# Start of the first FFN: PSUM placement of the early x transposes and timing of the first RMS statistics

A Trainium2 kernel in Tile, reviewed for correctness before it was run.

## The reference

~~~python
import jax
import jax.numpy as jnp
from jax import lax
import numpy as np
D_MODEL = 1024
BATCH = 1
SEQ = 256
DEPTH = 2
HEAD_DIM = 64
D_FF = 2816
RMS_EPS = 1e-6
Q_BLOCK = 128
NEG_INF = -1e30
LRU_WIDTH = 768
LRU_BLOCKS = 6
LRU_BLOCK_W = LRU_WIDTH // LRU_BLOCKS
CONV_WIDTH = 4
LRU_C = 8.0
NSA_HEADS = 12
NSA_KV_HEADS = 3
NSA_GROUP = NSA_HEADS // NSA_KV_HEADS
NSA_Q_W = NSA_HEADS * HEAD_DIM
NSA_KV_W = NSA_KV_HEADS * HEAD_DIM
CMP_BLOCK = 32
CMP_STRIDE = 16
CMP_HIDDEN = 256
SEL_BLOCK = 64
SEL_TOPN = 16
WIN = 512
FORCE_SCORE = 1e9
DIL_GROUPS = ((128, 1), (512, 4), (2048, 16))
DIL_HEADS_PER_GROUP = 4
DIL_HEADS = DIL_HEADS_PER_GROUP * len(DIL_GROUPS)
DIL_W = DIL_HEADS * HEAD_DIM
DIL_OUT_W = DIL_HEADS_PER_GROUP * HEAD_DIM
DIL_PAD = max(w for w, _ in DIL_GROUPS)
IN_SPLITS = (LRU_WIDTH, LRU_WIDTH,
             NSA_Q_W,
             NSA_KV_W, NSA_KV_W,
             NSA_KV_W, NSA_KV_W,
             NSA_KV_W, NSA_KV_W,
             NSA_HEADS * 3,
             DIL_W, DIL_W, DIL_W,
             D_MODEL, D_MODEL, D_MODEL)
IN_WIDTH = sum(IN_SPLITS)
IN_OFFSETS = tuple(int(o) for o in np.cumsum(IN_SPLITS)[:-1])
kernel_name = 'hybrid_rglru_nsa_dilated_macaron'
def rms_norm(x, g):
    xf = x.astype(jnp.float32)
    y = xf * lax.rsqrt(jnp.mean(xf * xf, axis=-1, keepdims=True) + RMS_EPS)
    return (y * g.astype(jnp.float32)).astype(x.dtype)
def swiglu(x, w1, w3, w2):
    return (jax.nn.silu(x @ w1) * (x @ w3)) @ w2
def masked_softmax(s, mask):
    s = jnp.where(mask, s, NEG_INF)
    m = jnp.max(s, axis=-1, keepdims=True)
    e = jnp.where(mask, jnp.exp(s - m), 0.0)
    den = jnp.maximum(jnp.sum(e, axis=-1, keepdims=True), 1e-30)
    return e / den, m + jnp.log(den)
def causal_conv(x, w, b):
    S_ = x.shape[1]
    xp = jnp.pad(x, ((0, 0), (CONV_WIDTH - 1, 0), (0, 0)))
    out = b
    for j in range(CONV_WIDTH):
        out = out + w[j] * xp[:, j:j + S_]
    return out
def rg_lru(x, w_a, b_a, w_i, b_i, lam):
    B_, S_, _ = x.shape
    xf = x.astype(jnp.float32)
    xb = xf.reshape(B_, S_, LRU_BLOCKS, LRU_BLOCK_W)
    r = jax.nn.sigmoid(jnp.einsum('bshi,hij->bshj', xb, w_a.astype(jnp.float32)).reshape(B_, S_, LRU_WIDTH) + b_a)
    i = jax.nn.sigmoid(jnp.einsum('bshi,hij->bshj', xb, w_i.astype(jnp.float32)).reshape(B_, S_, LRU_WIDTH) + b_i)
    log_a = -LRU_C * r * jax.nn.softplus(-lam.astype(jnp.float32))
    a = jnp.exp(log_a)
    u = jnp.sqrt(-jnp.expm1(2.0 * log_a)) * (i * xf)
    def combine(c1, c2):
        a1, b1 = c1
        a2, b2 = c2
        return a1 * a2, a2 * b1 + b2
    _, h = lax.associative_scan(combine, (a, u), axis=1)
    return h.astype(x.dtype)
def nsa_attention(q, k_cmp, v_cmp, k_slc, v_slc, k_win, v_win, gate_logits,
                  cmp_pos_k, cmp_pos_v, cmp_k_w1, cmp_k_w2, cmp_v_w1, cmp_v_w2):
    B_, S_ = q.shape[0], q.shape[1]
    scale = HEAD_DIM ** -0.5
    q = q.reshape(B_, S_, NSA_KV_HEADS, NSA_GROUP, HEAD_DIM)
    gates = jax.nn.sigmoid(gate_logits.astype(jnp.float32)).reshape(B_, S_, NSA_KV_HEADS, NSA_GROUP, 3)
    def to_heads(t):
        return t.reshape(B_, S_, NSA_KV_HEADS, HEAD_DIM)
    n_cmp = (S_ - CMP_BLOCK) // CMP_STRIDE + 1
    cmp_idx = np.arange(n_cmp)[:, None] * CMP_STRIDE + np.arange(CMP_BLOCK)[None, :]
    def compress(kv, pos, w1, w2):
        blocks = to_heads(kv)[:, cmp_idx] + pos[None, None, :, None, :]
        blocks = jnp.transpose(blocks, (0, 1, 3, 2, 4)).reshape(B_, n_cmp, NSA_KV_HEADS, CMP_BLOCK * HEAD_DIM)
        return jax.nn.gelu(blocks @ w1) @ w2
    kc = compress(k_cmp, cmp_pos_k, cmp_k_w1, cmp_k_w2)
    vc = compress(v_cmp, cmp_pos_v, cmp_v_w1, cmp_v_w2)
    cmp_end = jnp.asarray(np.arange(n_cmp) * CMP_STRIDE + CMP_BLOCK - 1, jnp.int32)
    n_sel = S_ // SEL_BLOCK
    n_top = min(SEL_TOPN, n_sel)
    sel_of_cmp = jax.nn.one_hot(jnp.asarray(np.arange(n_cmp) * CMP_STRIDE // SEL_BLOCK, jnp.int32),
                                n_sel, dtype=jnp.float32)
    sel_blk = jnp.arange(n_sel, dtype=jnp.int32)
    ks_t = jnp.transpose(to_heads(k_slc), (0, 2, 1, 3))
    vs_t = jnp.transpose(to_heads(v_slc), (0, 2, 1, 3))
    gather_rows = jax.vmap(jax.vmap(lambda src, idx: src[idx]))
    kw_p = jnp.pad(to_heads(k_win), ((0, 0), (WIN, 0), (0, 0), (0, 0)))
    vw_p = jnp.pad(to_heads(v_win), ((0, 0), (WIN, 0), (0, 0), (0, 0)))
    def block(qb):
        start = qb * Q_BLOCK
        t = start + jnp.arange(Q_BLOCK, dtype=jnp.int32)
        qq = lax.dynamic_slice_in_dim(q, start, Q_BLOCK, axis=1)
        gg = lax.dynamic_slice_in_dim(gates, start, Q_BLOCK, axis=1)
        s_c = jnp.einsum('bqkgd,bckd->bkgqc', qq, kc).astype(jnp.float32) * scale
        p_c, _ = masked_softmax(s_c, cmp_end[None, :] <= t[:, None])
        o_c = jnp.einsum('bkgqc,bckd->bqkgd', p_c.astype(vc.dtype), vc)
        imp = jnp.einsum('bkgqc,cn->bkqn', p_c, sel_of_cmp)
        cur = (t // SEL_BLOCK)[:, None]
        imp = jnp.where((sel_blk[None, :] == cur) | (sel_blk[None, :] == 0), FORCE_SCORE,
                        jnp.where(sel_blk[None, :] > cur, -1.0, imp))
        _, top = lax.top_k(imp, n_top)
        n_keys = n_top * SEL_BLOCK
        kpos = (top[..., None] * SEL_BLOCK + jnp.arange(SEL_BLOCK, dtype=jnp.int32)).reshape(
            B_, NSA_KV_HEADS, Q_BLOCK * n_keys)
        k_sel = gather_rows(ks_t, kpos).reshape(B_, NSA_KV_HEADS, Q_BLOCK, n_keys, HEAD_DIM)
        v_sel = gather_rows(vs_t, kpos).reshape(B_, NSA_KV_HEADS, Q_BLOCK, n_keys, HEAD_DIM)
        kpos = kpos.reshape(B_, NSA_KV_HEADS, 1, Q_BLOCK, n_keys)
        s_s = jnp.einsum('bqkgd,bkqnd->bkgqn', qq, k_sel).astype(jnp.float32) * scale
        p_s, _ = masked_softmax(s_s, kpos <= t[:, None])
        o_s = jnp.einsum('bkgqn,bkqnd->bqkgd', p_s.astype(v_sel.dtype), v_sel)
        k_w = lax.dynamic_slice_in_dim(kw_p, start, WIN + Q_BLOCK, axis=1)
        v_w = lax.dynamic_slice_in_dim(vw_p, start, WIN + Q_BLOCK, axis=1)
        wpos = start - WIN + jnp.arange(WIN + Q_BLOCK, dtype=jnp.int32)
        dist = t[:, None] - wpos[None, :]
        s_w = jnp.einsum('bqkgd,bskd->bkgqs', qq, k_w).astype(jnp.float32) * scale
        p_w, _ = masked_softmax(s_w, (dist >= 0) & (dist < WIN) & (wpos[None, :] >= 0))
        o_w = jnp.einsum('bkgqs,bskd->bqkgd', p_w.astype(v_w.dtype), v_w)
        o = gg[..., 0:1] * o_c + gg[..., 1:2] * o_s + gg[..., 2:3] * o_w
        return o.reshape(B_, Q_BLOCK, NSA_Q_W).astype(q.dtype)
    out = lax.map(block, jnp.arange(S_ // Q_BLOCK, dtype=jnp.int32))
    return jnp.transpose(out, (1, 0, 2, 3)).reshape(B_, S_, NSA_Q_W)
def dilated_attention(q, k, v):
    B_, S_ = q.shape[0], q.shape[1]
    scale = HEAD_DIM ** -0.5
    n_grp = len(DIL_GROUPS)
    shp = (B_, S_, n_grp, DIL_HEADS_PER_GROUP, HEAD_DIM)
    q = q.reshape(shp)
    pad = ((0, 0), (DIL_PAD, 0), (0, 0), (0, 0), (0, 0))
    k_p = jnp.pad(k.reshape(shp), pad)
    v_p = jnp.pad(v.reshape(shp), pad)
    def block(qb):
        start = qb * Q_BLOCK
        t = start + jnp.arange(Q_BLOCK, dtype=jnp.int32)
        qq = lax.dynamic_slice_in_dim(q, start, Q_BLOCK, axis=1)
        outs, lses = [], []
        for gi, (window, dil) in enumerate(DIL_GROUPS):
            n_keys = window // dil + 1
            kpos = t[:, None] - dil * jnp.arange(n_keys, dtype=jnp.int32)[None, :]
            idx = (kpos + DIL_PAD).reshape(-1)
            kg = jnp.take(k_p[:, :, gi], idx, axis=1).reshape(B_, Q_BLOCK, n_keys, DIL_HEADS_PER_GROUP, HEAD_DIM)
            vg = jnp.take(v_p[:, :, gi], idx, axis=1).reshape(B_, Q_BLOCK, n_keys, DIL_HEADS_PER_GROUP, HEAD_DIM)
            s = jnp.einsum('bqhd,bqnhd->bhqn', qq[:, :, gi], kg).astype(jnp.float32) * scale
            p, lse = masked_softmax(s, kpos >= 0)
            outs.append(jnp.einsum('bhqn,bqnhd->bqhd', p.astype(vg.dtype), vg))
            lses.append(jnp.transpose(lse[..., 0], (0, 2, 1)))
        wts = jax.nn.softmax(jnp.stack(lses, axis=-1), axis=-1)
        o = jnp.sum(jnp.stack(outs, axis=-1) * wts[:, :, :, None, :], axis=-1)
        return o.reshape(B_, Q_BLOCK, DIL_OUT_W).astype(q.dtype)
    out = lax.map(block, jnp.arange(S_ // Q_BLOCK, dtype=jnp.int32))
    return jnp.transpose(out, (1, 0, 2, 3)).reshape(B_, S_, DIL_OUT_W)
def hybrid_mixer(h, w_in, conv_w, conv_b, lru_wa, lru_ba, lru_wi, lru_bi, lru_lambda,
                 cmp_pos_k, cmp_pos_v, cmp_k_w1, cmp_k_w2, cmp_v_w1, cmp_v_w2,
                 w_up_a, w_up_b, w_up_c, w_out):
    (a_x, a_gate, b_q, b_kc, b_vc, b_ks, b_vs, b_kw, b_vw, b_gate,
     c_q, c_k, c_v, m_a, m_b, m_c) = jnp.split(h @ w_in, list(IN_OFFSETS), axis=-1)
    y_a = rg_lru(causal_conv(a_x, conv_w, conv_b), lru_wa, lru_ba, lru_wi, lru_bi, lru_lambda)
    y_a = (y_a * jax.nn.gelu(a_gate)) @ w_up_a
    y_b = nsa_attention(b_q, b_kc, b_vc, b_ks, b_vs, b_kw, b_vw, b_gate,
                        cmp_pos_k, cmp_pos_v, cmp_k_w1, cmp_k_w2, cmp_v_w1, cmp_v_w2) @ w_up_b
    y_c = dilated_attention(c_q, c_k, c_v) @ w_up_c
    merged = jax.nn.sigmoid(m_a) * y_a + jax.nn.sigmoid(m_b) * y_b + jax.nn.sigmoid(m_c) * y_c
    return merged @ w_out
def _normal(key, shape, scale):
    return jax.random.normal(key, shape, jnp.float32) * scale
def setup_inputs(seed: int = 0) -> dict:
    key = jax.random.key(seed)
    k = jax.random.split(key, 32)
    L = DEPTH
    a_lo, a_hi = 0.9 ** (1.0 / LRU_C), 0.999 ** (1.0 / LRU_C)
    a0 = jax.random.uniform(k[13], (L, LRU_WIDTH), jnp.float32, a_lo, a_hi)
    flat = CMP_BLOCK * HEAD_DIM
    return {
        'x': _normal(k[0], (BATCH, SEQ, D_MODEL), 1.0),
        'ffn1_norm': 1.0 + _normal(k[1], (L, D_MODEL), 0.01),
        'ffn1_w1': _normal(k[2], (L, D_MODEL, D_FF), D_MODEL ** -0.5),
        'ffn1_w3': _normal(k[3], (L, D_MODEL, D_FF), D_MODEL ** -0.5),
        'ffn1_w2': _normal(k[4], (L, D_FF, D_MODEL), D_FF ** -0.5),
        'mix_norm': 1.0 + _normal(k[5], (L, D_MODEL), 0.01),
        'w_in': _normal(k[6], (L, D_MODEL, IN_WIDTH), D_MODEL ** -0.5),
        'conv_w': _normal(k[7], (L, CONV_WIDTH, LRU_WIDTH), CONV_WIDTH ** -0.5),
        'conv_b': _normal(k[8], (L, LRU_WIDTH), 0.01),
        'lru_wa': _normal(k[9], (L, LRU_BLOCKS, LRU_BLOCK_W, LRU_BLOCK_W), LRU_BLOCK_W ** -0.5),
        'lru_ba': _normal(k[10], (L, LRU_WIDTH), 0.01),
        'lru_wi': _normal(k[11], (L, LRU_BLOCKS, LRU_BLOCK_W, LRU_BLOCK_W), LRU_BLOCK_W ** -0.5),
        'lru_bi': _normal(k[12], (L, LRU_WIDTH), 0.01),
        'lru_lambda': jnp.log(a0) - jnp.log1p(-a0),
        'cmp_pos_k': _normal(k[14], (L, CMP_BLOCK, HEAD_DIM), 0.1),
        'cmp_pos_v': _normal(k[15], (L, CMP_BLOCK, HEAD_DIM), 0.1),
        'cmp_k_w1': _normal(k[16], (L, flat, CMP_HIDDEN), flat ** -0.5),
        'cmp_k_w2': _normal(k[17], (L, CMP_HIDDEN, HEAD_DIM), CMP_HIDDEN ** -0.5),
        'cmp_v_w1': _normal(k[18], (L, flat, CMP_HIDDEN), flat ** -0.5),
        'cmp_v_w2': _normal(k[19], (L, CMP_HIDDEN, HEAD_DIM), CMP_HIDDEN ** -0.5),
        'w_up_a': _normal(k[20], (L, LRU_WIDTH, D_MODEL), LRU_WIDTH ** -0.5),
        'w_up_b': _normal(k[21], (L, NSA_Q_W, D_MODEL), NSA_Q_W ** -0.5),
        'w_up_c': _normal(k[22], (L, DIL_OUT_W, D_MODEL), DIL_OUT_W ** -0.5),
        'w_out': _normal(k[23], (L, D_MODEL, D_MODEL), D_MODEL ** -0.5),
        'ffn2_norm': 1.0 + _normal(k[24], (L, D_MODEL), 0.01),
        'ffn2_w1': _normal(k[25], (L, D_MODEL, D_FF), D_MODEL ** -0.5),
        'ffn2_w3': _normal(k[26], (L, D_MODEL, D_FF), D_MODEL ** -0.5),
        'ffn2_w2': _normal(k[27], (L, D_FF, D_MODEL), D_FF ** -0.5),
        'final_norm': 1.0 + _normal(k[28], (D_MODEL,), 0.01),
    }
def reference(x, ffn1_norm, ffn1_w1, ffn1_w3, ffn1_w2, mix_norm, w_in, conv_w, conv_b,
              lru_wa, lru_ba, lru_wi, lru_bi, lru_lambda, cmp_pos_k, cmp_pos_v,
              cmp_k_w1, cmp_k_w2, cmp_v_w1, cmp_v_w2, w_up_a, w_up_b, w_up_c, w_out,
              ffn2_norm, ffn2_w1, ffn2_w3, ffn2_w2, final_norm):
    for l in range(DEPTH):
        x = x + 0.5 * swiglu(rms_norm(x, ffn1_norm[l]), ffn1_w1[l], ffn1_w3[l], ffn1_w2[l])
        x = x + hybrid_mixer(rms_norm(x, mix_norm[l]), w_in[l], conv_w[l], conv_b[l],
                             lru_wa[l], lru_ba[l], lru_wi[l], lru_bi[l], lru_lambda[l],
                             cmp_pos_k[l], cmp_pos_v[l], cmp_k_w1[l], cmp_k_w2[l],
                             cmp_v_w1[l], cmp_v_w2[l], w_up_a[l], w_up_b[l], w_up_c[l], w_out[l])
        x = x + 0.5 * swiglu(rms_norm(x, ffn2_norm[l]), ffn2_w1[l], ffn2_w3[l], ffn2_w2[l])
    return rms_norm(x, final_norm)
_drawn_inputs = setup_inputs
def setup_inputs(seed=0):
    import zlib
    import numpy as np
    out = dict(_drawn_inputs(seed))
    spreads = {}
    factors = {'ffn1_norm': 8.0,
     'mix_norm': 8.0,
     'conv_b': 8.07,
     'lru_ba': 31.514,
     'lru_bi': 27.687,
     'cmp_pos_k': 8.0,
     'ffn2_norm': 59.818,
     'final_norm': 165.864,
     'cmp_pos_v': 30.785}
    for name, (base, spread) in spreads.items():
        noise = np.random.default_rng([zlib.crc32(name.encode()), seed]).standard_normal(out[name].shape)
        drawn = base * np.exp(spread * noise) if base else spread * noise
        out[name] = jnp.asarray(drawn.astype(out[name].dtype))
    for name, factor in factors.items():
        out[name] = (out[name] * factor).astype(out[name].dtype)
    return out
~~~

## The kernel before

This version passed the check below.

Parts that the change does not touch are left out, as marked.

~~~python
from collections import deque
from contextlib import ExitStack
from functools import partial
import numpy as np
import concourse.bass as bass
import concourse.tile as tile
from concourse import bacc, mybir
from concourse._compat import with_exitstack
F32 = mybir.dt.float32
F32R = mybir.dt.float32r
BF16 = mybir.dt.bfloat16
AF = mybir.ActivationFunctionType
OP = mybir.AluOpType
AX = mybir.AxisListType
D = 1024
S = 256
L = 2
FF = 2816
EPS = 1e-6
SCALE = 0.125
BIG = -1e30
DELAY = 3
UPS = (("a", 0), ("a", 1), ("b", 0), ("c", 0), ("b", 1), ("c", 1))
SHARE = {"a": 0.0, "k": 1.3, "q": 1.1, "v": 1.1, "d": 1.5, "m": 1.4, "u": 1.2}
LOOK = 2
GELU_C = 0.7978845608028654
GELU_S = 0.044715 ** 0.5
HEADS = (0, 4, 1, 5, 2, 6, 3, 7, 8, 9, 10, 11)
# ... lines 29 to 33 left out
CHUNKS = {
# ... lines 35 to 43 left out
BY_CHANNEL = {n for n in CHUNKS if n[0] in "akq" or n in ("d0", "d1", "d2", "d3", "d4", "d5")}
WIDTH = {n: len(c) for n, c in CHUNKS.items()}
W_IN_OFF = {}
# ... lines 47 to 50 left out
C_ID = 0
C_MASK = 128
C_CADD = C_MASK + 4 * 256
C_C01 = C_CADD + 30
C_BLK = C_C01 + 30
C_END = C_BLK + 4
# ... lines 57 to 77 left out
def lay_out(inp):
# ... lines 79 to 90 left out
    for n, cols in CHUNKS.items():
        k = 4 if n in BY_CHANNEL else 2
        w = inp["w_in"][:, :, list(cols)].reshape(L, 8 // k, k, 128, WIDTH[n]).transpose(0, 1, 3, 2, 4)
        parts.append(w.reshape(L, -1))
# ... lines 95 to 120 left out
def trunk(ctx, tc, T, out, depth=L):
    nc = tc.nc
    V, A, PE, G = nc.vector, nc.scalar, nc.tensor, nc.gpsimd
    cpool = ctx.enter_context(tc.tile_pool(name="consts", bufs=1))
    wpool = ctx.enter_context(tc.tile_pool(name="weights", bufs=4))
    big = ctx.enter_context(tc.tile_pool(name="big", bufs=14))
    work = ctx.enter_context(tc.tile_pool(name="work", bufs=2))
    accp = ctx.enter_context(tc.tile_pool(name="acc", bufs=3, space=bass.MemoryType.PSUM))
    stp = ctx.enter_context(tc.tile_pool(name="st", bufs=4, space=bass.MemoryType.PSUM))
    op_ = ctx.enter_context(tc.tile_pool(name="o", bufs=1, space=bass.MemoryType.PSUM))
    def acc():
        t = accp.tile([128, 512], F32, name="acc", tag="acc")
        return t
    def st(*shape):
        t = stp.tile([128] + list(shape), F32, name="st", tag="st")
        return t
    def slot(*shape, dt=F32):
        t = big.tile([128] + list(shape), dt, name="b", tag="b")
        return t
    x = cpool.tile([128, 2, D], F32, name="x")
    cst = cpool.tile([128, C_END], F32, name="cst")
    ident = cst[:, C_ID:C_ID + 128]
    A.dma_start(cst[:, :C_MASK], T["consts"][:, :C_MASK])
    def resident(n, shape, q=G):
        t = cpool.tile([128] + shape, F32, name=n)
# ... lines 146 to 153 left out
    def resident_later(n, shape):
        t = cpool.tile([128] + shape, F32, name=n)
# ... lines 156 to 172 left out
    eps = cpool.tile([128, 1], F32, name="eps")
    V.memset(eps, EPS)
    root = cpool.tile([128, 2], F32, name="root")
    A.copy(root[:, 0:1], eps)
    idle = work.tile([128, 512], BF16, name="junk", bufs=1)
    V.memset(idle, 0.0)
    warm = op_.tile([128, 512], F32, name="o", tag="o")
# ... lines 180 to 183 left out
    xhl = cpool.tile([128, 8, 2, S], F32R, name="xhl")
    xh, xl = xhl[:, :, 0], xhl[:, :, 1]
    ss = cpool.tile([128, 2, 2], F32, name="ss")
    expo = cpool.tile([128, 2], F32, name="expo")
    V.memset(expo, -0.5)
    rr = cpool.tile([128, 2], F32, name="rr")
    rh = cpool.tile([128, 2], F32, name="rh")
    R = cpool.tile([128, S], F32, name="R")
    w2k = cpool.tile([128, 2, 2, 64], F32, name="w2k")
    w2v = cpool.tile([128, 2, 64], F32, name="w2v")
    pc = cpool.tile([128, 2, 12, 32], F32, name="pc")
    G.memset(pc, 0.0)
    kc = cpool.tile([128, 2, 2, 15], F32, name="kc")
    G.memset(kc, 0.0)
    def split(src, hi, lo, scale=None):
        if scale is None:
            a = A.copy(hi, src)
            v = V.tensor_tensor(lo, src, hi.bitcast(F32), OP.subtract)
        else:
            a = A.activation(hi, src, AF.Copy, scale=scale)
            v = V.scalar_tensor_tensor(lo, src, scale, hi.bitcast(F32), op0=OP.mult, op1=OP.subtract)
        return a, v
    def softplus():
        t0, t1 = [work.tile([128, L, 6], F32, name=n) for n in ("t0", "t1")]
# ... lines 208 to 227 left out
    def tick(c):
        credit[0] = min(credit[0] + c, 4.0)
        while beside and credit[0] > 0:
            c = next(beside[0], None)
            if c is None:
                beside.popleft()
            else:
                credit[0] -= c
    def drain(g):
        while g in beside:
            tick(1.0)
    def after(n, f):
        waiting.append([n, f])
    def settle():
# ... lines 242 to 249 left out
    def stream():
        for l in range(depth):
            for f in (1, 2):
                for c, q in order(range(22), 3 if l == 0 and f == 1 else 2):
                    yield T[f"w13_{f}"][l, c, q]
                for c in range(2):
# ... lines 256 to 259 left out
                for n, q in order(n for n in CHUNKS if n[0] == "a") + [
                        (n, q) for n in CHUNKS if n[0] != "a" for q in range(2 if n in BY_CHANNEL else 4)]:
                    w = 1024 if n in BY_CHANNEL else 2 * WIDTH[n]
                    o = W_IN_OFF[n] + q * 128 * w
                    yield T["w_in"][l, o:o + 128 * w].rearrange("(p c) -> p c", p=128)
                for n, c in UPS:
                    for q in range(T["up_" + n].shape[2]):
                        yield T["up_" + n][l, c, q]
                for q0 in (0, 2):
                    for c in range(2):
                        for q in (q0, q0 + 1):
                            yield T["w_out"][l, q, c]
    pieces = stream()
    ahead = deque()
    casts = []
    def load(parts=1, between=None):
        nxt = next(pieces, None)
        if nxt is None:
            return None
        n = nxt.shape[1]
        raw = wpool.tile([128, 1024], F32, name="raw", tag="raw", bufs=3)
        step = n // parts
        for c in range(0, n, step):
            if c:
                between()
            nc.sync.dma_start(raw[:, c:c + step], nxt[:, c:c + step])
        return raw, n
    def halve(raw, n, parts=1):
        wh = wpool.tile([128, 1024], F32R, name="wh", tag="wh")
        wl = wpool.tile([128, 1024], F32R, name="wl", tag="wl")
        ahead.append((wh, wl, n))
        step = n // parts
        def part(c):
            casts[:] = [split(raw[:, c:c + step], wh[:, c:c + step], wl[:, c:c + step])]
        return [partial(part, c) for c in range(0, n, step)]
    def fetch():
        piece = load()
        if piece is not None:
            for part in halve(*piece):
                part()
    def weights(n):
        while len(ahead) <= (LOOK if not k_first else 0):
            before = len(ahead)
            fetch()
            if len(ahead) == before:
                break
        wh, wl, w = ahead.popleft()
        assert w == n
        return wh, wl
    def by_row(lhs, accs, n, first, last):
        wh, wl = weights(2 * n)
        for t in range(2):
            for k in range(2):
                h, l = wh[:, k * n:(k + 1) * n], wl[:, k * n:(k + 1) * n]
                ah, al = [a[:, 128 * t:128 * t + 128] for a in lhs(k)]
                PE.matmul(accs[t][:, :n], ah, h, start=first and k == 0, stop=False)
                PE.matmul(accs[t][:, :n], ah, l, start=False, stop=False)
                PE.matmul(accs[t][:, :n], al, h, start=False, stop=last and k == 1)
        settle()
    k_first = [True] * 3
    early = {}
    def by_channel(half, a):
        wh, wl = weights(1024)
        steps = [(m, k) for m in range(2) for k in range(4)]
        if k_first:
            k_first.pop()
            steps = [(m, k) for k in range(4) for m in range(2)]
        for m, k in steps:
            c = slice(256 * k + 128 * m, 256 * k + 128 * m + 128)
            first, last = half == 0 and k == 0, half == 1 and k == 3
            PE.matmul(a[m], wh[:, c], xhl[:, 4 * half + k], start=first, stop=False, skip_group_check=True)
            p = PE.matmul(a[m][:, 0:S], wl[:, c], xh[:, 4 * half + k], start=False, stop=last, skip_group_check=True)
            if early and (len(k_first), m, k) in early:
                early.pop((len(k_first), m, k))(p)
        settle()
    def packed(half, a):
        wh, wl = weights(1024)
        for m in range(2):
            o = a[:, S * m:S * m + S]
            for k in range(4):
                c = slice(256 * k + 128 * m, 256 * k + 128 * m + 128)
                first, last = half == 0 and k == 0 and m == 0, half == 1 and k == 3 and m == 1
                PE.matmul(o, wh[:, c], xh[:, 4 * half + k], start=first, stop=False, skip_group_check=True)
                PE.matmul(o, wh[:, c], xl[:, 4 * half + k], start=False, stop=False, skip_group_check=True)
                PE.matmul(o, wl[:, c], xh[:, 4 * half + k], start=False, stop=last, skip_group_check=True)
        settle()
    def halves(a):
        return a.rearrange("p (b c) -> p b c", b=2)
    def channels(steps, use, share=0.0):
        accs = {}
        for c, q in steps:
            if isinstance(c, int):
                if q == 0:
                    accs[c] = acc(), st(512)
                by_channel(q, accs[c])
                if q == 1:
                    a = accs.pop(c)
                    sums = work.tile([128, 2, S], F32, name="sums")
                    for m in range(2):
                        A.copy(sums[:, m], a[m][:, S:])
                        V.tensor_tensor(sums[:, m], a[m][:, 0:S], sums[:, m], OP.add)
                    use(c, sums)
            else:
                if q == 0:
                    accs[c] = acc()
                packed(q, accs[c])
                if q == 1:
                    use(c, halves(accs.pop(c)))
            tick(share)
    def from_x(g):
        return lambda k: (xh[:, 2 * g + k, :], xl[:, 2 * g + k, :])
    def turn(ps, blocks):
        for b, bl in enumerate(blocks):
            for t in range(2):
                r = PE.transpose(ps[:, b, t, :], bl[t], ident)
        return r
    def turn_x(g, half):
        for j in (2 * half, 2 * half + 1):
            ps = st(2, 2, 128)
            turn(ps, [[x[:, t, 128 * k:128 * k + 128] for t in range(2)] for k in (2 * j, 2 * j + 1)])
            for b in range(2):
                k = 2 * j + b
                split(ps[:, b].rearrange("p t c -> p (t c)"), xh[:, k, :], xl[:, k, :], g[:, k:k + 1])
    def turn_one(g, k, warm_up=0):
        ps = st(2, 128)
        for t in range(2):
            last = PE.transpose(ps[:, t], x[:, t, 128 * k:128 * k + 128], ident)
        if warm_up:
            with tc.issue_after(last.ins):
                keep_warm(warm_up)
        return split(ps.rearrange("p t c -> p (t c)"), xh[:, k, :], xl[:, k, :], g[:, k:k + 1])
    def square_sum(t, c):
        junk = work.tile([128, 512], BF16, name="junk", bufs=1)
        A.activation(junk, x[:, t, 512 * c:512 * c + 512], AF.Square, accum_out=ss[:, t, c:c + 1])
    last_rms = []
    def inv_rms():
        ms = work.tile([128, 2], F32, name="ms")
        G.tensor_tensor(ms, ss[:, :, 0], ss[:, :, 1], OP.add)
        G.tensor_scalar(ms, ms, 1.0 / D, EPS, op0=OP.mult, op1=OP.add)
        G.tensor_tensor(rr, ms, expo, OP.pow)
        last_rms[:] = [G.tensor_scalar(rh, rr, 0.5, None, op0=OP.mult)]
    def spread_rms():
        ps = st(S)
        for t in range(2):
            PE.matmul(ps[:, 128 * t:128 * t + 128], rr[:, t:t + 1].to_broadcast([128, 128]), ident,
                      start=True, stop=True)
        A.copy(R, ps)
    def norm_start(g):
        if not early:
            after(1, lambda: turn_x(g, 1))
        def squares():
            with tc.issue_after(casts[0][0].ins):
                for t in range(2):
                    square_sum(t, 1)
        after(2, squares)
        after(2, inv_rms)
        after(3, spread_rms)
    def ffn(f, l, g, g_next, last_silu=None):
        norm_start(g)
        gh = [slot(6, S, dt=F32R) for _ in range(4)]
        gl = [slot(6, S, dt=F32R) for _ in range(4)]
        def gated(c, sums):
            V.tensor_tensor(sums[:, 0], sums[:, 0], R, OP.mult)
            A.activation(sums[:, 0], sums[:, 0], AF.Silu)
            V.tensor_tensor(sums[:, 1], sums[:, 1], sums[:, 0], OP.mult)
            i, j = divmod(c, 6)
            split(sums[:, 1], gh[i][:, j], gl[i][:, j])
            if c == 21 and last_silu is not None:
                last_silu(sums[:, 0])
        channels(order(range(22), 3 if l == 0 and f == 1 else 2), gated)
        def from_g(q):
            def lhs(k):
                i, j = divmod(2 * q + k, 6)
                return gh[i][:, j, :], gl[i][:, j, :]
            return lhs
        for c in range(2):
            accs = [acc(), acc()]
            for q in range(11):
                by_row(from_g(q), accs, 512, q == 0, q == 10)
            for t in range(2):
                xs = x[:, t, 512 * c:512 * c + 512]
                V.scalar_tensor_tensor(xs, accs[t], rh[:, t:t + 1], xs, op0=OP.mult, op1=OP.add)
            if c == 0 and g_next is not None:
                after(DELAY, lambda: turn_x(g_next, 0))
            if c == 0 or g_next is None:
                after(4 - 4 * c, lambda c=c: [square_sum(t, c) for t in range(2)])
        if g_next is None:
            settle()
    def mixer(l, g_mix, g_next):
        norm_start(g_mix)
        lru_w = slot(2, 6, 128)
        cws, sums_c = [], []
        def load_cw(h):
            cws.append({})
            for n in "kv":
                for q in range(4 * h, 4 * h + 4):
                    if n == "k":
                        w = work.tile([128, 2, 256], F32, name="cw1", bufs=4)
                    else:
                        w = work.tile([128, 2, 256], F32, name="cw2", tag="p", bufs=4)
                    cws[h][n, q] = w
                    G.dma_start(w.rearrange("p a b -> p (a b)"), T[f"cmp_{n}_w1"][l, q])
        def load_small():
            with tc.issue_after(last_rms[0].ins):
                G.dma_start(lru_w[:, 0], T["lru_wa"][l])
                G.dma_start(lru_w[:, 1], T["lru_wi"][l])
                for s in range(2):
                    G.dma_start(w2k[:, :, s, :], T["cmp_k_w2"][:, l])
                G.dma_start(w2v, T["cmp_v_w2"][:, l])
                load_cw(0)
        after(4, load_small)
        def rows(n):
            accs = [acc(), acc()]
            for q in range(4):
                by_row(from_x(q), accs, WIDTH[n], q == 0, q == 3)
                tick(SHARE[n[0]] * WIDTH[n] / 512)
            return accs
        def normed(dst, src, p=slice(0, 128)):
            V.tensor_tensor(dst, src, R[p, None, :].to_broadcast([p.stop - p.start, src.shape[1], S]), OP.mult)
        def plain(k, *numbers):
            return [(f"{k}{i}", q) for i in numbers for q in range(2)]
        def scaled(dst, src, t, on_v):
            if on_v:
                V.tensor_scalar(dst, src, rr[:, t:t + 1], None, op0=OP.mult)
            else:
                A.activation(dst, src, AF.Copy, scale=rr[:, t:t + 1])
        ax = slot(6, 259)
        ag = slot(6, S)
        G.memset(ax[:, :, 0:3], 0.0)
        def take_a(n, sums):
            k = 2 * int(n[1])
            normed(ax[:, k:k + 2, 3:] if k < 6 else ag[:, k - 6:k - 4, :], sums)
        channels(order(n for n in CHUNKS if n[0] == "a"), take_a)
        ya_parts = []
        def three(a, i):
            return a[:, i:i + 3].rearrange("p a b -> p (a b)")
        def lru(between):
            xc, th, u, s = slot(6, S), slot(6, S), slot(6, S), slot(6, S)
            for i in range(6):
                V.tensor_scalar(xc[:, i], ax[:, i, 0:S], cw[:, l, 0, i:i + 1], cb[:, l, i:i + 1],
                                op0=OP.mult, op1=OP.add)
                for j in range(1, 4):
                    V.scalar_tensor_tensor(xc[:, i], ax[:, i, j:j + S], cw[:, l, j, i:i + 1], xc[:, i],
                                           op0=OP.mult, op1=OP.add)
                yield 1.2
                ps = st(2, S)
                for k in range(2):
                    PE.matmul(ps[:, k], lru_w[:, k, i, :], xc[:, i], start=True, stop=True)
                A.activation(th[:, i], ps[:, 0], AF.Tanh, bias=hba[:, l, i:i + 1], scale=0.5)
                A.activation(u[:, i], ps[:, 1], AF.Tanh, bias=hbi[:, l, i:i + 1], scale=0.5)
                A.activation(s[:, i], th[:, i], AF.Tanh, bias=sp2[:, l, i:i + 1], scale=sp2[:, l, i:i + 1])
                A.activation(th[:, i], th[:, i], AF.Exp, bias=sp4[:, l, i:i + 1], scale=sp4[:, l, i:i + 1])
                yield 0.7
                V.scalar_tensor_tensor(u[:, i], u[:, i], 1.0, xc[:, i], op0=OP.add, op1=OP.mult)
                V.scalar_tensor_tensor(u[:, i], th[:, i], 1.0, u[:, i], op0=OP.add, op1=OP.mult)
            for i in (0, 3):
                A.activation(three(s, i), three(s, i), AF.Sqrt)
            hs = xc
            for i in range(6):
                V.tensor_tensor(u[:, i], u[:, i], s[:, i], OP.mult)
                V.tensor_tensor_scan(hs[:, i], th[:, i], u[:, i], 0.0, op0=OP.mult, op1=OP.add)
                yield 0.9
            between()
            yah, yal = [slot(6, S, dt=F32R) for _ in range(2)]
            ya_parts.extend((yah, yal))
            for i in (0, 3):
                v, z, h = three(ag, i), three(s, i), three(hs, i)
                A.activation(z, v, AF.Square, scale=GELU_S)
                V.scalar_tensor_tensor(z, z, 1.0, v, op0=OP.add, op1=OP.mult)
                A.activation(z, z, AF.Tanh, scale=GELU_C)
                yield 0.9
                V.scalar_tensor_tensor(z, z, 1.0, v, op0=OP.add, op1=OP.mult)
                V.tensor_tensor(z, z, h, OP.mult)
                split(z, three(yah, i), three(yal, i), 0.25)
                yield 2.6
        def products(h):
            if h == 0:
                sums_c.append(st(256))
            for q in range(4 * h, 4 * h + 4):
                for j in range(2):
# ... lines 540 to 549 left out
        def take_k(n, sums):
            for m in range(2):
                i = 2 * int(n[1]) + m
                if i < 3:
                    for par in range(2):
# ... lines 555 to 557 left out
                        G.dma_start(kvT[o, k, :], kvT[p, k, :])
                else:
                    normed(kT[:, i - 3:i - 2], sums[:, m:m + 1])
        channels(plain("k", 0, 1), take_k, SHARE["k"])
        M = slot(2, 16, 48)
# ... lines 563 to 575 left out
        def compress():
# ... lines 577 to 579 left out
            z = work.tile([128, 256], F32, name="z", tag="sums")
            p2 = [st(2, 45), st(2, 45)]
            for i in range(2):
                p = slice(64 * i, 64 * i + 45)
# ... lines 584 to 592 left out
            hk = work.tile([128, 2, 45], F32, name="hk", bufs=1)
# ... lines 594 to 600 left out
            yield 1.0
            ps = st(45)
            for m in range(2):
                PE.matmul(ps, w2k[:, m].rearrange("p s d -> p (s d)"), hk[:, m, :], start=m == 0, stop=m == 1)
            for par in range(2):
                p = slice(64 * par, 64 * par + 64)
                A.copy(kc[p, 0, par], ps[p, 15 * par:15 * par + 15])
                A.copy(kc[p, 1, par], ps[p, 30:45])
            ps = st(2, 64)
            for y in range(2):
                for m in range(2):
# ... lines 612 to 640 left out
        gates = work.tile([128, 2, 36], F32, name="gates")
# ... lines 642 to 646 left out
        def turn_p(p0, p1, on_v):
            ps = st(3, 128)
            PE.transpose(ps[:, 0], p0, ident)
            PE.transpose(ps[:, 1], p1[:, 0:128], ident)
            PE.transpose(ps[:, 2], p1[:, 128:256], ident)
            pt = work.tile([128, 384], F32, name="pt", bufs=8)
            if on_v:
                V.tensor_copy(pt, ps.rearrange("p a b -> p (a b)"))
            else:
                A.copy(pt, ps.rearrange("p a b -> p (a b)"))
            return pt
# ... lines 658 to 664 left out
        def sparse():
            sh = [128, 2, 12, 15]
            ps = st(2, 12, 16)
            for i in range(6):
                for t in range(2):
                    PE.matmul(ps[:, t, 2 * i:2 * i + 2, 0:15], qT[:, i, 128 * t:128 * t + 128],
                              kc[:, i // 4], start=True, stop=True)
            e = work.tile(sh, F32, name="ce", tag="sums")
# ... lines 673 to 675 left out
            m = work.tile([128, 2, 12], F32, name="cm")
# ... lines 677 to 687 left out
            pct = work.tile([128, 3, S], F32, name="pct", bufs=1)
            for y in range(3):
                ps = st(2, 128)
                for t in range(2):
                    PE.transpose(ps[:, t], pc[:, t, 4 * y:4 * y + 4, :].rearrange("p g c -> p (g c)"), ident)
# ... lines 693 to 695 left out
            def scores(i):
                prob = []
                for par in range(2):
                    mx = work.tile([128, 2, 2], F32, name="mx", bufs=4)
                    den = work.tile([128, 2, 2], F32, name="den", bufs=4)
                    pp = work.tile([128, 2, 384], F32, name="p", tag="p", bufs=4)
                    p = [pp[:, :, 0:128], pp[:, :, 128:384]]
                    for t in range(2):
                        w = 128 * (t + 1)
                        ps = st(2, w)
                        q = (qa, qb)[par][:, i, 128 * t:128 * t + 128]
                        for k in (kh, kl):
                            ks = k[:, par:4:2, 0:w] if i < 4 else k[:, 4:6, 0:w]
                            PE.matmul(ps, q, ks, start=k is kh, stop=k is kl)
                        for b in range(2):
# ... lines 711 to 730 left out
            for i in range(6):
                weigh(i, prob)
                nxt = scores(i + 1) if i < 5 else None
                yield 4.2
                e = i % 2
# ... lines 736 to 743 left out
                o = op_.tile([128, 2, S], F32, name="o", tag="o")
# ... lines 745 to 748 left out
                for e in range(2):
                    for b in range(2):
                        cols = [192 * b + 64 * (par if i < 4 else 2) for par in range(2)]
                        values(o[:, e], vT, cols, [pts[e, b, 0], pts[e, b, 1]], False, e == 1 and b == 1)
                split(o.rearrange("p e s -> p (e s)"), *[y[:, i - 1:i + 1, :].rearrange("p e s -> p (e s)") for y in yb_parts])
# ... lines 754 to 757 left out
        def take_d(n, sums):
            k = 2 * int(n[1])
            normed(dq[:, k:k + 2, :] if k < 6 else dk[:, k - 6:k - 4, :], sums)
        channels(plain("d", 0, 1, 2, 3, 4, 5), take_d, SHARE["d"])
        dv = slot(2, 768)
# ... lines 763 to 767 left out
        def dilated():
# ... lines 769 to 771 left out
            mx = [work.tile([128, 2, 2, 3], F32, name="dmx") for _ in range(2)]
            den = [work.tile([128, 2, 2, 3], F32, name="dden") for _ in range(2)]
            p = {}
            def scores(pair):
                ps = {}
                for jp, g in pair:
                    i = 2 * g + jp
                    for par in range(2):
                        ps[jp, g, par] = st(384)
                    for t in range(2):
                        for par in range(2):
                            half = slice(64 * par, 64 * par + 64)
                            PE.matmul(ps[jp, g, par][:, 128 * t:128 * t + 128 * (t + 1)],
                                      dq[half, i, 128 * t:128 * t + 128], dk[half, i, 0:128 * (t + 1)],
                                      start=True, stop=True)
                for jp, g in pair:
                    pp = work.tile([128, 2, 384], F32, name="p", tag="p", bufs=4)
                    for t in range(2):
                        s = slice(128 * t, 128 * t + 128 * (t + 1))
                        for par in range(2):
                            q = p[jp, g, par, t] = pp[:, par, s]
                            V.tensor_tensor_reduce(q, ps[jp, g, par][:, s], mask(1 + g, t), -SCALE, 3e38, OP.add,
                                                   OP.min, mx[jp][:, t, par, g:g + 1])
                            A.activation(q, q, AF.Exp, bias=mx[jp][:, t, par, g:g + 1], scale=-1.0,
                                         accum_out=den[jp][:, t, par, g:g + 1])
            def merge(jp):
                m = work.tile([128, 2, 2], F32, name="dm")
                spread = m[:, :, :, None].to_broadcast([128, 2, 2, 3])
                V.tensor_reduce(m, mx[jp], AX.X, OP.min)
                V.tensor_tensor(mx[jp], spread, mx[jp], OP.subtract)
                A.activation(mx[jp], mx[jp], AF.Exp)
                V.tensor_tensor(den[jp], den[jp], mx[jp], OP.mult)
                V.tensor_reduce(m, den[jp], AX.X, OP.add)
                V.reciprocal(m, m)
                V.tensor_tensor(mx[jp], mx[jp], spread, OP.mult)
                for g in range(3):
                    for par in range(2):
                        for t in range(2):
                            q = p[jp, g, par, t]
                            V.tensor_scalar(q, q, mx[jp][:, t, par, g:g + 1], None, op0=OP.mult)
            def turned(jp):
                return {(g, par): turn_p(p[jp, g, par, 0], p[jp, g, par, 1], 0) for g in range(3) for par in range(2)}
            def weighted(jp, pts):
                o = op_.tile([128, S], F32, name="o", tag="o")
                for g in range(3):
                    cols = [256 * g + 64 * (2 * jp + par) for par in range(2)]
                    values(o, dv, cols, [pts[g, 0], pts[g, 1]], g == 0, g == 2)
                split(o, yc[:, 0, jp, :], yc[:, 1, jp, :])
            scores(units[0:2])
            yield 2.8
            scores(units[2:4])
            yield 2.8
            merge(0)
            yield 2.4
            pts = turned(0)
            yield 0.2
            scores(units[4:6])
            yield 2.8
            weighted(0, pts)
            yield 0.4
            merge(1)
            yield 2.4
            pts = turned(1)
            yield 0.6
            weighted(1, pts)
            yield 0.4
        g_dil = dilated()
        beside.append(g_dil)
        mg = {(c, t): slot(3, 512) for c in range(2) for t in range(2)}
        for c in range(2):
            for b in range(3):
                accs = rows(f"m{c}{b}")
                for t in range(2):
                    A.activation(mg[c, t][:, b, :], accs[t], AF.Tanh, scale=rh[:, t:t + 1])
        def up(b, c):
            ng = (3, 3, 1)[b]
            if b < 2:
                parts = (ya_parts, yb_parts)[b]
            else:
                parts = [yc_parts[0][:, 0], yc_parts[0][:, 1]]
            accs = [acc(), acc()]
            for q in range(ng):
                by_row(lambda k: (parts[0][:, 2 * q + k, :], parts[1][:, 2 * q + k, :]),
                       accs, 512, q == 0, q == ng - 1)
                tick(SHARE["u"])
            for t in range(2):
                g = mg[c, t]
                V.scalar_tensor_tensor(g[:, b], g[:, b], 1.0, accs[t], op0=OP.add, op1=OP.mult)
                if b:
                    V.tensor_tensor(g[:, 0], g[:, 0], g[:, b], OP.add)
        drain(g_lru)
        up(0, 0)
        up(0, 1)
        drain(g_nsa)
        up(1, 0)
        drain(g_dil)
        up(2, 0)
        merged = [slot(4, S, dt=F32R) for _ in range(4)]
        def turn_m(c):
            for j in range(2):
                ps = st(2, 2, 128)
                turn(ps, [[mg[c, t][:, 0, 128 * k:128 * k + 128] for t in range(2)] for k in (2 * j, 2 * j + 1)])
                split(ps.rearrange("p b t c -> p (b t c)"),
                      merged[2 * c][:, 2 * j:2 * j + 2, :].rearrange("p b c -> p (b c)"),
                      merged[2 * c + 1][:, 2 * j:2 * j + 2, :].rearrange("p b c -> p (b c)"), 0.5)
        after(DELAY, lambda: turn_m(0))
        up(1, 1)
        up(2, 1)
        after(2, lambda: turn_m(1))
        def from_m(q):
            def lhs(k):
                c, j = divmod(2 * q + k, 4)
                return merged[2 * c][:, j, :], merged[2 * c + 1][:, j, :]
            return lhs
        fourth = op_.tile([128, 512], F32, name="o", tag="o")
        accs = [[acc(), acc()], [acc(), fourth]]
        for q0 in (0, 2):
            for c in range(2):
                for q in (q0, q0 + 1):
                    by_row(from_m(q), accs[c], 512, q == 0, q == 3)
                if q0 == 0:
                    continue
                for t in range(2):
                    xs = x[:, t, 512 * c:512 * c + 512]
                    V.tensor_tensor(xs, accs[c][t], xs, OP.add)
                if c == 0:
                    after(1, lambda: turn_x(g_next, 0))
                    after(3, lambda: [square_sum(t, 0) for t in range(2)])
    sp2, sp4, hba, hbi = [cpool.tile([128, L, 6], F32, name=n) for n in ("sp2", "sp4", "hba", "hbi")]
    def first_squares():
        with tc.issue_after(casts[0][0].ins):
            for t in range(2):
                square_sum(t, 0)
    after(2, first_squares)
    after(8, load_later)
    def later_softplus():
        with tc.issue_after(casts[0][1].ins):
            softplus()
    after(12, later_softplus)
    gf = []
    def prepare(a):
        gf.append(slot(D))
        G.dma_start(gf[0], T["final_norm"].to_broadcast([128, D]))
        A.activation(root[:, 0:1], a[:, 0:1], AF.Sqrt, bias=eps, scale=0.0)
    g0 = gn["ffn1_norm"][:, 0, :]
    first = [load(2, lambda: load_x(256, 512)), load(), load()]
    load_x(512, 1024)
    parts = [f for i, piece in enumerate(first) for f in halve(*piece, 2 - min(i, 1))]
    def next_part(ready):
        with tc.issue_after(ready[0].ins), tc.issue_after(ready[1].ins):
            parts.pop(0)()
    def turn_after(product, k):
        with tc.issue_after(product.ins):
            return turn_one(g0, k)
    made = [turn_one(g0, 0), turn_one(g0, 1, 4)]
    next_part(made[0])
    next_part(made[1])
    def second(product):
        turn_after(product, 2)
        made = turn_after(product, 3)
        next_part(made)
        next_part(made)
    early[2, 1, 0] = second
    for k in range(4):
        early[0, 1, k] = partial(turn_after, k=4 + k)
    for l in range(depth):
        g1, gm, g2 = [gn[n][:, l, :] for n in ("ffn1_norm", "mix_norm", "ffn2_norm")]
        ffn(1, l, g1, gm)
        mixer(l, gm, g2)
        if l + 1 < depth:
            ffn(2, l, g2, gn["ffn1_norm"][:, l + 1, :])
        else:
            ffn(2, l, g2, None, prepare)
    dst = out.rearrange("(t p) d -> p t d", p=128)
    for t in range(2):
        V.tensor_tensor(root[:, t:t + 1], ss[:, t, 0:1], ss[:, t, 1:2], OP.add)
        A.activation(root[:, t:t + 1], root[:, t:t + 1], AF.Sqrt, bias=eps, scale=1.0 / D)
        V.reciprocal(root[:, t:t + 1], root[:, t:t + 1])
        for c in range(2):
            s = slice(512 * c, 512 * c + 512)
            V.scalar_tensor_tensor(x[:, t, s], x[:, t, s], root[:, t:t + 1], gf[0][:, s], op0=OP.mult, op1=OP.mult)
            (nc.sync if c else A).dma_start(dst[:, t, s], x[:, t, s])
def build(arrays, depth=L):
    nc = bacc.Bacc("TRN2", target_bir_lowering=False, num_devices=1)
    T = {n: nc.dram_tensor(n, v.shape, mybir.dt.from_np(v.dtype), kind="ExternalInput").ap()
         for n, v in arrays.items()}
    out = nc.dram_tensor("out_0_dram", (S, D), F32, kind="ExternalOutput").ap()
    with tile.TileContext(nc) as tc:
        trunk(tc, T, out, depth)
    return nc
def kernel(**inputs):
    from concourse.bass_utils import run_bass_kernel_spmd
    arrays = lay_out({k: np.asarray(v) for k, v in inputs.items()})
    nc = build(arrays)
    names = list(arrays)
    r = run_bass_kernel_spmd(nc, [{n: arrays[n] for n in names}], core_ids=[0])
    return r.results[0]["out_0_dram"].reshape(1, S, D)
~~~

## The change

At the start, three chunks of the first FFN hold three of the four `st` banks, so the transposes of x blocks 4 to 7 all queue for one bank. The change sends blocks 5 and 7 through the idle `o` bank, so that one block's transpose overlaps the split of the block before it. It also delays the first square sums, the inverse RMS and its spread by two weight pieces, keeping ScalarE free for the splits that TensorE waits on. Later norms keep their old timing.

~~~diff
--- before.py
+++ after.py
@@ -380,9 +380,9 @@
             for b in range(2):
                 k = 2 * j + b
                 split(ps[:, b].rearrange("p t c -> p (t c)"), xh[:, k, :], xl[:, k, :], g[:, k:k + 1])
     def turn_one(g, k, warm_up=0):
-        ps = st(2, 128)
+        ps = op_.tile([128, 2, 128], F32, name="o", tag="o") if k in (5, 7) else st(2, 128)
         for t in range(2):
             last = PE.transpose(ps[:, t], x[:, t, 128 * k:128 * k + 128], ident)
         if warm_up:
             with tc.issue_after(last.ins):
@@ -410,11 +410,12 @@
         def squares():
             with tc.issue_after(casts[0][0].ins):
                 for t in range(2):
                     square_sum(t, 1)
-        after(2, squares)
-        after(2, inv_rms)
-        after(3, spread_rms)
+        late = 2 * bool(early)
+        after(2 + late, squares)
+        after(2 + late, inv_rms)
+        after(3 + late, spread_rms)
     def ffn(f, l, g, g_next, last_silu=None):
         norm_start(g)
         gh = [slot(6, S, dt=F32R) for _ in range(4)]
         gl = [slot(6, S, dt=F32R) for _ in range(4)]
@@ -901,9 +902,9 @@
     def first_squares():
         with tc.issue_after(casts[0][0].ins):
             for t in range(2):
                 square_sum(t, 0)
-    after(2, first_squares)
+    after(4, first_squares)
     after(8, load_later)
     def later_softplus():
         with tc.issue_after(casts[0][1].ins):
             softplus()
~~~

## The check

The check is the build for the chip, then a run in the instruction-level simulator with its race detector on. The run must end, and the outputs must be finite and agree with the reference within bounds. The ways it can end:

A. it passes
B. a data race: two accesses to the same memory (SBUF, PSUM or DRAM) that nothing orders, a PSUM bank conflict among them
C. a semaphore race: a wait that different increments can meet, or an increment or clear that is not ordered with a wait and can change what the wait sees
D. deadlock or hang: instructions wait on each other for ever, whether the build finds the cycle, the simulator stops, or the run times out
E. NaN or inf turns up in an output or on the way
F. wrong values: finite, but they differ from the reference by more than the check allows
G. a read of memory that was never written or still holds another tile's data, or an access out of bounds
H. the build refuses the kernel: no space, an operand or instruction that the hardware rules do not allow, or a check of the builder such as low-precision accumulation
I. the chip stops the program with an error

## The review, before the run

**Transposes through `o`.** The pool `op_` has one buffer, and its first owner is `warm`. The last visible `keep_warm` call is in `turn_one(g0, 1, 4)`, which is traced before `early[0, 1, k]` can fire. No later access to `warm` is visible, so block 5 waits only for earlier TensorE work. Block 7 waits for block 5's `split`, which needs neither block 7 nor a later product. No slot cycle is seen.

The tile `[128, 2, 128]` F32 takes 1 KiB of a 2 KiB bank. Its access pattern and the `rearrange` in `split` are the same as with `st`. The next `o` tile is in the mixer. Safe.

**PSUM count.** There are 3 `acc`, 4 `st` and 1 `o`, which is eight banks. With three chunks open, three `acc` and three `st` are held. Blocks 4 and 6 share the fourth `st`. Safe.

**xh and xl.** Blocks 4 to 7 are still traced inside the third `by_channel`, before any product of half 1. Order unchanged.

**ss and rr.** `first_squares` is registered before `squares` and `inv_rms`, and all three now have count 4. If `settle` runs due entries in list order, both halves of `ss` are written before `G.tensor_tensor(ms, ss[:, :, 0], ss[:, :, 1], OP.add)`. `rr` is written before `spread_rms` at 5. `casts[0]` is filled by then. Safe.

**R, the doubtful place.** The writer is `A.copy(R, ps)` in `spread_rms`. The first reader is `V.tensor_tensor(sums[:, 0], sums[:, 0], R, OP.mult)` in `gated`. Tile derives dependencies from the order in which the code traces accesses, so the writer must be traced first.

- `settle()` runs once at the end of each `by_channel`, and `channels` calls `use(c, sums)` right after the `by_channel` with `q == 1`.
- `order(range(22), 3)` opens three chunks, which agrees with `k_first = [True] * 3` and three `acc` buffers. The fourth step must therefore be a second half, since a fourth open chunk has no `acc` slot. `gated` is first called after the fourth `settle`.
- Nothing visible calls `settle` before the first `norm_start`.
- `early` holds five entries at that call, so `late` is 2 and `spread_rms` is registered with count 5.

The bodies of `settle` and `order` are not shown, but the passing version pins the count. In later FFNs `order(range(22), 2)` makes the first use follow the third piece, and `after(3, spread_rms)` had to run by then. A count of n therefore runs no later than the n-th `settle`. The explicit `settle()` that follows `after(0, ...)` fits the usual decrement and test for zero or below. With that reading, the old first FFN wrote R at settle 3 and read it after settle 4. The new one reads R after settle 4 and writes it at settle 5.

R is allocated by `R = cpool.tile([128, S], F32, name="R")` with no memset, and this is the first norm, so not even a stale value exists. The read of R gets no dependency on the later copy; the copy instead becomes a write after that read. Chunk 0 of layer 0 would be scaled by memory that was never written. A `late` of 1 would still fit; 2 is one piece too many. The only escape is a `settle` that fires one call earlier than its counts suggest.

How it surfaces is less certain. The read itself may be refused, the NaN fill may be seen in the product, or the build may object because a tile gets its slot at its first write and this read comes before it.

**Other effects.** `load_later` at 8 and `later_softplus` at 12 are unchanged. `idle` shares the tag `junk` with `square_sum`, but its last visible use precedes the squares. Numerics are otherwise unchanged.

The least trust belongs to `after(3 + late, spread_rms)` against the first `gated` call.

Chances: A 0.17, B 0.02, C 0.01, D 0.10, E 0.14, F 0.04, G 0.43, H 0.08, I 0.01.

Forecast: G

## The result

The version read memory that it had not written, or went out of bounds.

~~~text
RuntimeError: Attempt to read data for sbuf tensor R_110 (id: 26) accessed memory that's uninitialized
~~~

## The repair

A later version passed the same check. Against the failing version:

~~~diff
--- before.py
+++ after.py
@@ -266,18 +266,19 @@
                     for q in range(T["up_" + n].shape[2]):
                         yield T["up_" + n][l, c, q]
                 for q0 in (0, 2):
                     for c in range(2):
                         for q in (q0, q0 + 1):
                             yield T["w_out"][l, q, c]
     pieces = stream()
     ahead = deque()
     casts = []
+    hold = []
     def load(parts=1, between=None):
         nxt = next(pieces, None)
         if nxt is None:
             return None
         n = nxt.shape[1]
         raw = wpool.tile([128, 1024], F32, name="raw", tag="raw", bufs=3)
         step = n // parts
         for c in range(0, n, step):
             if c:
@@ -290,19 +291,24 @@
         ahead.append((wh, wl, n))
         step = n // parts
         def part(c):
             casts[:] = [split(raw[:, c:c + step], wh[:, c:c + step], wl[:, c:c + step])]
         return [partial(part, c) for c in range(0, n, step)]
     def fetch():
         piece = load()
         if piece is not None:
             for part in halve(*piece):
-                part()
+                if hold:
+                    made = hold.pop()
+                    with tc.issue_after(made[0].ins), tc.issue_after(made[1].ins):
+                        part()
+                else:
+                    part()
     def weights(n):
         while len(ahead) <= (LOOK if not k_first else 0):
             before = len(ahead)
             fetch()
             if len(ahead) == before:
                 break
         wh, wl, w = ahead.popleft()
         assert w == n
         return wh, wl
@@ -310,19 +316,19 @@
         wh, wl = weights(2 * n)
         for t in range(2):
             for k in range(2):
                 h, l = wh[:, k * n:(k + 1) * n], wl[:, k * n:(k + 1) * n]
                 ah, al = [a[:, 128 * t:128 * t + 128] for a in lhs(k)]
                 PE.matmul(accs[t][:, :n], ah, h, start=first and k == 0, stop=False)
                 PE.matmul(accs[t][:, :n], ah, l, start=False, stop=False)
                 PE.matmul(accs[t][:, :n], al, h, start=False, stop=last and k == 1)
         settle()
-    k_first = [True] * 3
+    k_first = [True] * 4
     early = {}
     def by_channel(half, a):
         wh, wl = weights(1024)
         steps = [(m, k) for m in range(2) for k in range(4)]
         if k_first:
             k_first.pop()
             steps = [(m, k) for k in range(4) for m in range(2)]
         for m, k in steps:
             c = slice(256 * k + 128 * m, 256 * k + 128 * m + 128)
@@ -408,19 +414,19 @@
         if not early:
             after(1, lambda: turn_x(g, 1))
         def squares():
             with tc.issue_after(casts[0][0].ins):
                 for t in range(2):
                     square_sum(t, 1)
         late = 2 * bool(early)
         after(2 + late, squares)
         after(2 + late, inv_rms)
-        after(3 + late, spread_rms)
+        after(3 + late // 2, spread_rms)
     def ffn(f, l, g, g_next, last_silu=None):
         norm_start(g)
         gh = [slot(6, S, dt=F32R) for _ in range(4)]
         gl = [slot(6, S, dt=F32R) for _ in range(4)]
         def gated(c, sums):
             V.tensor_tensor(sums[:, 0], sums[:, 0], R, OP.mult)
             A.activation(sums[:, 0], sums[:, 0], AF.Silu)
             V.tensor_tensor(sums[:, 1], sums[:, 1], sums[:, 0], OP.mult)
             i, j = divmod(c, 6)
@@ -926,21 +932,25 @@
             return turn_one(g0, k)
     made = [turn_one(g0, 0), turn_one(g0, 1, 4)]
     next_part(made[0])
     next_part(made[1])
     def second(product):
         turn_after(product, 2)
         made = turn_after(product, 3)
         next_part(made)
         next_part(made)
-    early[2, 1, 0] = second
+    def third(product, k):
+        made = turn_after(product, k)
+        if k == 4:
+            hold.append(made)
+    early[3, 1, 0] = second
     for k in range(4):
-        early[0, 1, k] = partial(turn_after, k=4 + k)
+        early[1, 1, k] = partial(third, k=4 + k)
     for l in range(depth):
         g1, gm, g2 = [gn[n][:, l, :] for n in ("ffn1_norm", "mix_norm", "ffn2_norm")]
         ffn(1, l, g1, gm)
         mixer(l, gm, g2)
         if l + 1 < depth:
             ffn(2, l, g2, gn["ffn1_norm"][:, l + 1, :])
         else:
             ffn(2, l, g2, None, prepare)
     dst = out.rearrange("(t p) d -> p t d", p=128)
~~~

## Which parts matter

Each of these was run through the same check:

- only the part of the repair at lines 275 to 275 (from `def load(parts=1, between=None):`) of the failing version: read memory that it had not written, or went out of bounds, as before
- only the part of the repair at lines 319 to 319 (from `k_first = [True] * 3`) of the failing version: read memory that it had not written, or went out of bounds ("RuntimeError: Attempt to read data for sbuf tensor wh_132 (id: 40) accessed memory that's uninitialized")
- only the part of the repair at lines 417 to 417 (from `after(3 + late, spread_rms)`) of the failing version: passed the check

## Why

**The fault.** It lies in two lines of `norm_start`: `late = 2 * bool(early)` and `after(3 + late, spread_rms)`. At the first `norm_start`, `early` holds five entries: the one set to `second` and the four set in the loop over `k`. So `late` is 2 and `spread_rms` waits for the fifth `settle()`. Later norms find `early` empty and keep count 3.

**The order of events.**
1. `channels(order(range(22), 3 ...), gated)` opens three chunks, and each first half ends in one `settle()`.
2. The fourth step is the second half of a chunk. Its `by_channel` ends in the fourth `settle()`, which runs the entries with count 4: the square sums and `inv_rms`.
3. `channels` then calls `use(c, sums)`. `gated` traces `V.tensor_tensor(sums[:, 0], sums[:, 0], R, OP.mult)`.
4. Only the fifth `settle()`, in the next step, traces `spread_rms`, whose last line is `A.copy(R, ps)`.

Dependencies follow the order of tracing. At step 3 `R` has no traced write: it comes from a plain `cpool.tile([128, S], F32, name="R")` with no memset, and this is the first norm of the kernel. The multiply therefore waits for nothing that fills `R`, and the later copy can only be ordered behind that read. The simulator stops at the read and names `R_110`.

In the version before, count 3 put the write at the third `settle()`, one step ahead of the read.

**What cures it.** The run of the single line `after(3 + late // 2, spread_rms)` passed. The count becomes 3 + 1 = 4, so the copy is traced in the fourth `settle()`, just before the call of `gated`. `inv_rms` also has count 4 and is registered first, so `rr` is written before `spread_rms` reads it. This is a cure: the write now precedes the read in the trace, and the usual wait is made from that. The pass at 4 and the failure at 5 agree with one count per `settle()` call: count 4 is traced before the first read of `R` and count 5 after it. The body of `settle` is left out.

**What has nothing to do with it.** The line `hold = []` alone left the failure as it was. What `hold` and `third` add is to tie the cast of a fetched piece behind the split of block 4; no run applied that machinery as a whole without the line at 417.

`k_first = [True] * 4` alone failed on another tensor, `wh_132`. The keys of `early` count `len(k_first)` after the pop. With four entries and the old keys, `second` fires in the second `by_channel` instead of the first. That `by_channel` begins to use its own weight piece before `second` has traced the cast. Blocks 2 and 3 of `xh` are late in the same way for the first `by_channel`. The new keys `early[3, 1, 0]` and `early[1, 1, k]` put the hooks back into the first and third calls. So the length of `k_first` and the keys of `early` are one separate change and have to be altered together.

The other parts of the failing change, the `o` bank for blocks 5 and 7 and the count 4 for the squares and `inv_rms`, stand in the version that passed.

**Not settled.** Which piece `wh_132` belongs to, and why the simulator reported it rather than `xhl`, is not shown. Whether the rest of the repair gains time is not shown either.

## On a chip

Yes, it would do harm: nothing in the program makes the first multiply by `R` wait for `A.copy(R, ps)`, so the first chunk to be finished in layer 0 would be scaled by whatever bytes that SBUF held, and the result would be wrong. This rests on the order of the code; no chip run is shown.

## The review in hindsight

The review was right. The deciding step was to count both sides in `settle()` calls: "The new one reads R after settle 4 and writes it at settle 5." It took `late` as 2 from the five entries of `early`. It placed the first `gated` call after the fourth `settle()` from the three `acc` buffers and the place of `use(c, sums)`. It also checked that `R` has no memset and that this is the first norm, which separates an unwritten read from a stale value.

The bodies of `settle` and `order` are left out, and the review pinned the count with the passing version's later FFNs instead. The single-line run bears this out.

One remark holds for `R` but not for the kernel as changed: "A `late` of 1 would still fit". It would move `squares` and `inv_rms` to 3 while `after(4, first_squares)` stays, so `inv_rms` would read `ss[:, :, 0]` before its first traced write. That variant was not run; the run that passed moved only `spread_rms`, to 4.

## What to carry to other kernels

When a producer is registered in a deferred queue and its count is raised, count the queue's firings up to the first consumer, and require the write to be traced before that read. Where dependencies come from trace order, a write traced one step late does not delay the reader; it leaves the reader with no wait on that write. Count for the first use in the kernel, where nothing has been written yet, and again for later uses, which may run on other counts and can read older data without any complaint. Hooks keyed by the length of a list, as `early` is by `len(k_first)`, need their keys checked when that list's starting length changes.
